# A change to a kernel

A Trainium2 kernel in raw Bass. Each change is traced through the code before it is run; then its result is given, and at the end why.

## The inputs

From the reference program:

~~~python
D_MODEL = 1024
BATCH = 1
SEQ = 512
DEPTH = 2
N_GROUPS = 4
GROUP_WIDTH = D_MODEL // N_GROUPS
D_MIX = N_GROUPS * GROUP_WIDTH
HEAD_DIM = 64
CHUNK = 64
EPS = 1e-6
MASK_VALUE = -1e30
MIN_POS = 1e-30
HA = GROUP_WIDTH // HEAD_DIM
DK_A = HEAD_DIM
DV_A = HEAD_DIM
HB = GROUP_WIDTH // HEAD_DIM
DK_B = HEAD_DIM // 2
DV_B = HEAD_DIM
GLA_GATE_RANK = 16
GLA_GATE_NORMALIZER = 16.0
HC = GROUP_WIDTH // HEAD_DIM
MLA_Q_RANK = 256
MLA_KV_RANK = 128
MLA_NOPE = 64
MLA_ROPE = 32
MLA_V = HEAD_DIM
ROPE_THETA = 10000.0
Q_BLOCK = 128
HD = GROUP_WIDTH // HEAD_DIM
DK_D = HEAD_DIM
DV_D = HEAD_DIM
GDN_CONV = 4
D_FF = 2816
FFN_CONV = 3
IN_SPLITS = (
    HA * DK_A, HA * DK_A, HA * DV_A, HA * DV_A,
    HB * DK_B, HB * DK_B, HB * DV_B, GLA_GATE_RANK, HB * DV_B,
    MLA_Q_RANK, MLA_KV_RANK, MLA_ROPE,
    HD * DK_D, HD * DK_D, HD * DV_D, HD, HD, HD * DV_D,
)
D_IN = sum(IN_SPLITS)
N_A_LAYERS = DEPTH // 2
N_B_LAYERS = DEPTH - N_A_LAYERS
MAIN_W = (3 * D_MODEL) // 4
def setup_inputs(seed=0):
    out = dict(first_inputs(seed))
    for name, value in second_inputs(seed + 1).items():
        if name != "x":
            out[name + "_2"] = value
    return out
def setup_inputs(seed=0):
    import zlib
    import numpy as np
    out = dict(_drawn_inputs(seed))
    spreads = {}
    factors = {'mla_q_norm_g': 2.733,
     'mem_2': 2.969,
     'a_norm_2': 8.0,
     'a_q_norm_2': 8.0,
     'a_k_norm_2': 8.0,
     'a_lambda_q1_2': 8.0,
     'a_lambda_k1_2': 6.183,
     'a_lambda_k2_2': 5.481,
     'a_subln_2': 8.0,
     'kv_norm_2': 8.0,
     'b_norm_2': 8.0,
     'mem_norm_2': 8.0,
     'mem_w_kv_2': 2.918,
     'mem_q_norm_2': 8.0,
     'mem_k_norm_2': 8.0}
    for name, (base, spread) in spreads.items():
        noise = np.random.default_rng([zlib.crc32(name.encode()), seed]).standard_normal(out[name].shape)
        drawn = base * np.exp(spread * noise) if base else spread * noise
        out[name] = jnp.asarray(drawn.astype(out[name].dtype))
    for name, factor in factors.items():
        out[name] = (out[name] * factor).astype(out[name].dtype)
    return out
~~~

## The kernel

This version passes the check below. Parts that the changes do not touch are left out, as marked.

~~~python
import numpy as np
import concourse.bass as bass
from concourse import mybir
from contextlib import ExitStack
F32 = mybir.dt.float32
F32R = mybir.dt.float32r
BF16 = mybir.dt.bfloat16
ACT = mybir.ActivationFunctionType
ALU = mybir.AluOpType
AX = mybir.AxisListType
P = 128
S = 512
D = 1024
KD = D // P
TT = S // P
DEPTH = 2
HEAD = 64
CH = 64
NCH = S // CH
# ... lines 20 to 26 left out
RING = 4
ARENA = 56
class Plan:
    def __init__(self):
        self.blocks = []
        self.units = []
        self.first = {}
# ... lines 34 to 48 left out
    def slots(self):
# ... lines 50 to 128 left out
def laid_out(plan, sources):
    out = np.zeros((plan.slots, P, SLOT_BLOCKS * P), np.float32)
    for b, block in enumerate(plan.blocks):
# ... lines 132 to 141 left out
for _n, _w in (("ident", P), ("ones", P), ("blk64", P), ("tri", P), ("until", CH),
               ("strict", CH), ("upper", CH), ("eye", P), ("blk16", CH), ("off32", CH), ("causal", P), ("sbmask", P), ("ropem", P), ("ropep", P),
               ("levels", 7 * CH), ("decay", 8 * CH), ("hm2", 2), ("hm4", 4), ("eps", 1), ("inv", 1), ("cosm", S), ("sinm", S)):
# ... lines 145 to 156 left out
def constants():
# ... lines 158 to 164 left out
    put("ident", i == j)
# ... lines 166 to 171 left out
    put("eye", np.eye(P))
    put("upper", np.where(r > s, NEG, 0.0))
    put("blk16", r // 16 == s // 16)
    put("off32", (r // 32 == s // 32) & (r // 16 != s // 16))
    put("causal", np.where(j > i, NEG, 0.0))
# ... lines 177 to 188 left out
    t = np.arange(S)[None, :]
    put("levels", np.tile(np.concatenate(level_masks(), axis=1), (2, 1)))
    put("decay", np.tile(np.concatenate(decay_sums(), axis=1), (2, 1)))
# ... lines 192 to 197 left out
    ang = np.arange(S, dtype=np.float32)[:, None] * inv[None, :]
    cm, sm = np.ones((96, S)), np.zeros((96, S))
# ... lines 200 to 252 left out
class Order:
    def __init__(self, eng, sem):
        self.eng, self.sem, self.count = eng, sem, {}
    def __call__(self, ins, sem=None):
        sem = sem or self.sem
# ... lines 258 to 263 left out
class Chain:
    def __init__(self, order):
        self.order, self.last = order, None
# ... lines 267 to 270 left out
    def __call__(self, ins, sem=None):
        sem = sem or self.order.sem
# ... lines 273 to 280 left out
class Banks:
    def __init__(self, banks, ready, used):
        self.banks, self.ready, self.used = banks, ready, used
        self.filled = self.taken = 0
# ... lines 285 to 296 left out
class Ring:
    def __init__(self, banks, ready, emptied):
        self.banks, self.ready, self.done = banks, ready, emptied
        self.filled = 0
# ... lines 301 to 310 left out
    def emptied(self, eng, n):
        eng.wait_ge(self.free(n), n // len(self.banks) + 1)
class Chip:
    SIGNALS = ("vec_step act_step pool_step dense_ready dense_used t_ready t_used v_ready v_used o_ready o_used  "
               "const_in ones_in x_in x2_in small_in conv_ready sig_ready sq_ready rstd_ready kn_ready y_ready  "
               "soft_ready lg_ready state_ready gate_ready q_ready s_ready h_ready res_ready conv2_ready gelu_ready  "
               "up_ready prod_ready sums_ready negm_ready p_ready w_ready hi_ready lo_ready part_used x_hi x_lo  "
               "f_ready ln_ready kd_ready xl_ready cut_ready silu_ready pt_ready l_ready sum_ready r_ready a_ready  "
               "rope_ready tab_ready stored mem_ready d_ready").split()
    DELTA_SIGNALS = ("log_ready dcum_ready decay_ready kb_ready nt_ready nf_ready x16_ready inv_ready kt_ready xt_ready  "
                     "nlg_ready lgt_ready emptied0 emptied1 emptied2 emptied3 emptied4 emptied5").split()
    def __init__(self, nc, ctx):
# ... lines 323 to 328 stand in the diff
        def sb(name, cols):
            tensor = ctx.enter_context(nc.sbuf_tensor(name, [P, cols], F32))
            bases[name] = nc.sbuf_base - 4 * cols
            return tensor
        self.ring = sb("ring", RING * SLOT_BLOCKS * P)
        self.xT = sb("xT", KD * S)
        self.hT = sb("hT", KD * S)
        self.oT = sb("oT", KD * S)
        self.const = sb("const", CONST_COLS)
        self.small = sb("small", max(DEPTH * SMALL_COLS, SMALL2_COLS))
        self.lbt = sb("lbt", 4 * DEPTH)
        self.lbc = sb("lbc", 4)
        self.arena = sb("arena", ARENA * S)
        self.stat = sb("stat", 64)
        self.eye_b, self.causal_b = (ctx.enter_context(nc.sbuf_tensor(n, [P, P], BF16))[:, :] for n in ("eye_b", "causal_b"))
        self.banks = ctx.enter_context(nc.psum_tensor("banks", [P, 8 * 512], F32))
        self.psum = [self.banks[:, 512 * i:512 * (i + 1)] for i in range(8)]
        rounded = lambda name, n: [nc.alloc_sbuf_tensor_at(f"{name}_r{i}", [P, S], F32R, offset=bases[name] + 4 * S * i)[:, :]
                                   for i in range(n)]
        self.hT_r, self.oT_r, self.arena_r = rounded("hT", KD), rounded("oT", KD), rounded("arena", ARENA)
        same = lambda name: nc.alloc_sbuf_tensor_at(f"{name}_r", [P, CONST[name][1]], F32R, offset=bases["const"] + 4 * CONST[name][0])[:, :]
        self.decay_r, self.eye_r, self.upper_r = same("decay"), same("eye"), same("upper")
    def x(self, k):
        return self.xT[:, k * S:(k + 1) * S]
    def h(self, k):
        return self.hT[:, k * S:(k + 1) * S]
    def o(self, k):
        return self.oT[:, k * S:(k + 1) * S]
    def t(self, i, n=1):
        return self.arena[:, i * S:(i + n) * S]
# ... lines 359 to 364 left out
    def c(self, name):
        o, w = CONST[name]
        return self.const[:, o:o + w]
# ... lines 368 to 373 left out
        self.V = Banks(self.psum[4:6], self.sem("v_ready"), self.sem("v_used"))
        self.O = Banks(self.psum[6:8], self.sem("o_ready"), self.sem("o_used"))
        two = lambda i: self.banks[:, 512 * i:512 * (i + 2)].rearrange("p (b c) -> p b c", b=2)
        self.G = Banks([two(4), two(6)], self.sem("v_ready"), self.sem("v_used"))
    def sem(self, name):
        return self.flags[name]
    def finish(self, also=()):
        numbers = [s.num for s in self.flags.values()]
        self.nc.gpsimd.sem_clear(range(min(numbers), max(numbers) + 1))
        self.flags, self.spare = self.spare, self.flags
        if also:
            numbers = [s.num for s in also]
# ... lines 386 to 393 stand in the diff
        return self.chip.ring[:, at:at + n * P]
    def load(self, sp, i):
        at = i % RING * SLOT_BLOCKS * P
        sp.dma_start(self.chip.ring[:, at:at + SLOT_BLOCKS * P], self.slot_of(i)).then_inc(self.chip.w_loaded[i % RING], 16)
# ... lines 398 to 405 stand in the diff
            sp.wait_ge(self.chip.sem("lo_ready"), split.last_chunk(last) + 1)
            at = b * SLOT_BLOCKS * P
            sp.dma_start(self.chip.ring[:, at:at + SLOT_BLOCKS * P], self.slot_of(self.plan.slots + b)).then_inc(
# ... lines 409 to 415 stand in the diff
                if split and split.last_chunk(i - RING) is not None:
                    sp.wait_ge(self.chip.sem("lo_ready"), split.last_chunk(i - RING) + 1)
                else:
                    sp.wait_ge(self.chip.sem("dense_ready"), min(self.free_after[i] + ahead, u1 - 1) - u0 + 1)
# ... lines 420 to 427 stand in the diff
class Split:
    def __init__(self, chip, stream, u0, u1, tiles, group=0):
        self.chip, self.stream, self.tiles = chip, stream, tiles
        units = stream.plan.units
        b, end = units[u0][1], units[u1 - 1][1] + units[u1 - 1][2]
        self.chunks = []
        while b < end:
            n = min(SPLIT_BLOCKS, end - b, SLOT_BLOCKS - b % SLOT_BLOCKS)
            self.chunks.append((b, n))
            b += n
        self.chunks[0:2 * group] = self.chunks[0:2 * group:2] + self.chunks[1:2 * group:2]
        self.chunk_of = {b + i: (c, i) for c, (b, n) in enumerate(self.chunks) for i in range(n)}
        self.used, inner = [], 0
        for b, n in self.chunks:
            last = max(u for u in range(u0, u1) if units[u][1] < b + n)
            if units[last][1] + units[last][2] == b + n:
                self.used.append((last, "dense_ready", last - u0 + 1))
            else:
                inner += 1
                self.used.append((last, "part_used", inner))
        self.hi_made = self.lo_made = 0
# ... lines 449 to 458 left out
    def scalar_chunks(self, act, count):
        for c in range(self.hi_made, count):
# ... lines 461 to 466 left out
            act.activation(hi, self.stream.block(b, n), ACT.Copy).then_inc(self.chip.sem("hi_ready"), 1)
# ... lines 468 to 487 left out
def hi_part(chip, act, k, src, hi):
    act.activation(hi, src, ACT.Copy).then_inc(chip.sem("x_hi"), 1)
# ... lines 490 to 503 left out
def split_product_steps(chip, pe, split, u, rhs, each=None):
    _, b0, nk = split.stream.plan.units[u]
# ... lines 506 to 514 left out
def product_steps(chip, pe, stream, u, rhs, m=P, each=None):
    _, b0, nk = stream.plan.units[u]
# ... lines 517 to 530 left out
def dense_evac(chip, act, ops):
    bank = chip.dense.take(act)
    for i, (func, scale, dst, rows) in enumerate(ops):
        ins = act.activation(dst, bank[rows, :], func, scale=scale)
        if i == len(ops) - 1:
            ins.then_inc(chip.sem("dense_used"), 1)
class Meanwhile:
    def __init__(self, chip, stream, u0, u1, evac, rhs):
        self.chip, self.stream, self.u0, self.u1, self.evac, self.rhs = chip, stream, u0, u1, evac, rhs
        self.made = self.emptied = u0
        self.walk = None
    def steps(self, pe):
        for u in range(self.u0, self.u1):
            for k in product_steps(self.chip, pe, self.stream, u, self.rhs):
                if k == self.stream.plan.units[u][2] - 1:
# ... lines 546 to 576 left out
def gather_square(chip, vec, v, k, sq, total, before=0):
# ... lines 578 to 580 left out
def gathered_sum(chip, pe, sq, total, before=0):
# ... lines 582 to 585 left out
def gathered_rstd(chip, act, order, r, sums=0):
    act.wait_ge(chip.sem("sums_ready"), sums + 2)
    order(act.activation(r, chip.psum[NORM_BANK], ACT.Ln, bias=chip.c("eps"), scale=1.0 / D))
    order(act.activation(r, r, ACT.Exp, scale=-0.5), chip.sem("rstd_ready"))
def norm_sum(chip, pe, i, sq, width=S):
# ... lines 591 to 595 left out
def norm_rstd(chip, act, order, n, r, count=KD, size=D, width=S):
    act.wait_ge(chip.sem("sums_ready"), (n + 1) * count)
    order(act.activation(r, chip.psum[NORM_BANK][:, 0:width], ACT.Ln, bias=chip.c("eps"), scale=1.0 / size))
    order(act.activation(r, r, ACT.Exp, scale=-0.5), chip.sem("rstd_ready"))
def rstd(chip, act, order, dst, bank, size, done, bias="eps"):
    order(act.activation(dst, bank, ACT.Ln, bias=chip.c(bias)[0:dst.shape[0]], scale=1.0 / size), chip.sem("t_used"))
    order(act.activation(dst, dst, ACT.Exp, scale=-0.5), done)
GROUP = 3
class Arrival:
    def __init__(self, chip, split, u0, gain, hi, lo, r, sq=None, added=None, plain=None):
        self.plain = plain
        self.chip, self.split, self.units = chip, split, [split.stream.plan.units[u] for u in range(u0, u0 + GROUP)]
        self.gain, self.hi, self.lo, self.r, self.sq, self.added = gain, hi, lo, r, sq, added
        self.last = u0 + GROUP - 1
    def tensor(self, pe):
        chip = self.chip
# ... lines 612 to 620 left out
    def scalar(self, act, a):
        chip, split, sq = self.chip, self.split, self.sq
        split.scalar_chunks(act, GROUP)
        for k in range(KD):
            if self.added:
                act.wait_ge(chip.sem("res_ready"), k + 1)
            act.activation(self.hi(k), chip.x(k), ACT.Copy, scale=self.gain(k)).then_inc(chip.sem("x_hi"), 1)
# ... lines 628 to 633 left out
            if self.plain:
                act.activation(self.plain(k), chip.x(k), ACT.Copy, scale=self.gain(k)).then_inc(chip.sem("f_ready"), 1)
# ... lines 636 to 640 left out
        chip, split = self.chip, self.split
# ... lines 642 to 671 left out
def input_stage(chip, stream, l, added):
    nc = chip.nc
    chip.start(dense=7)
# ... lines 675 to 681 left out
    with nc.Block() as block:
        @block.sync
        def _(sp):
            stream.loads(sp, u0, u1, split)
        @block.scalar
        def _(act):
            a = Order(act, chip.sem("act_step"))
            arrival.scalar(act, a)
            for i in range(len(dst) + 1):
                if i < len(dst):
                    split.scalar(act, u0 + i)
                if 0 <= i - 1 < 6:
                    act.wait_ge(chip.sem("dense_used"), i + 1)
                    act.activation(cv[i - 1], raw[i - 1], ACT.Copy, scale=chip.s("conv_d", 4 * (i - 1) + 3)).then_inc(chip.sem("cut_ready"), 1)
                if 7 <= i < len(dst):
                    act.wait_ge(chip.sem("dense_used"), i + 1)
                    act.activation(chip.t(DZS + i - 7), dst[i], ACT.Sigmoid)
                if 0 <= i - 3 < 6:
                    act.wait_ge(chip.sem("conv_ready"), i - 2)
                    act.activation(raw[i - 3], cv[i - 3], ACT.Sigmoid).then_inc(chip.sem("sig_ready"), 1)
                if 0 <= i - 4 < 4:
                    act.wait_ge(chip.sem("silu_ready"), i - 3)
# ... lines 704 to 709 stand in the diff
                pool.wait_ge(chip.sem("rstd_ready"), 1)
            for k in range(KD):
                pool.wait_ge(chip.sem("f_ready"), k + 1)
                pool.tensor_tensor(chip.h(k), chip.h(k), r, ALU.mult).then_inc(chip.sem("pool_step"), 1)
        @block.vector
        def _(vec):
            v = Order(vec, chip.sem("vec_step"))
            free = Chain(v)
            free(vec.tensor_copy(chip.lbc[:, :], chip.lbt[:, 4 * l:4 * l + 4]))
            arrival.vector(vec, v)
            for i in range(len(dst) + 1):
# ... lines 721 to 724 left out
                if 0 <= i - 2 < 6:
# ... lines 726 to 728 left out
                    for j in range(1, 4):
                        v(vec.scalar_tensor_tensor(cv[n][:, j:], raw[n][:, :S - j], w(3 - j), cv[n][:, j:], ALU.mult, ALU.add),
# ... lines 731 to 741 left out
    chip.finish()
# ... lines 743 to 746 left out
def delta_stage(chip, stream):
# ... lines 748 to 751 left out
    for i in range(2):
        evac.append([(ACT.Copy, 1.0, chip.t(AI + i), ALL)])
    for i in range(2):
        evac.append([(ACT.Copy, 1.0, chip.t(AQ + i), ALL), (ACT.Sigmoid, 1.0, chip.t(AQS + i), ALL)])
# ... lines 756 to 782 left out
    pair_view = lambda t0: chip.arena[:, t0 * S:(t0 + 2) * S]
    col = lambda x: slice(x * CH, (x + 1) * CH)
    half = lambda e: slice(64 * e, 64 * e + 64)
    nlg = pair_view(35).rearrange("p (x e c) -> p x e c", x=8, e=2)
    tokens = lambda t0: pair_view(t0).rearrange("p (e t h c) -> p t e h c", e=2, t=TT, h=2)
    last_col = lambda zz: chip.oT[:, 0:2 * S].rearrange("p (h t z c) -> p z t h c", h=2, t=TT, z=2)[:, zz, :, :, CH - 1:CH].broadcast_to(
# ... lines 789 to 792 left out
    with nc.Block() as block:
        @block.sync
        def _(sp):
            stream.loads(sp, u0, u1)
        @block.tensor
        def _(pe):
# ... lines 799 to 806 left out
            def turned(name, src):
                bank = fill(name)
                for t in range(TT):
                    ins = pe.transpose(bank[:, t * P:(t + 1) * P], src[:, t * P:(t + 1) * P], chip.c("ident"))
                made(ins)
            def product(name, e, lhsT, rhs):
                bank = fill(f"{name}{e}")
                for x in range(8):
                    for zz in range(2):
                        r = rhs[half(zz), half(zz)] if rhs is IDENT else rhs[e][half(zz), col(x)]
                        ins = pe.matmul(bank[half(zz), col(x)], lhsT[e][half(zz), col(x)], r, start=True, stop=True)
                made(ins)
            def gram(names, left, right):
                banks = [fill(n) for n in names]
                for t in range(TT):
                    for h in range(2):
                        for zz in range(2):
                            c = 2 * t + zz
                            for e in range(2):
                                ins = pe.matmul(banks[e][half(zz), col(2 * t + h)], left[h][half(e), col(c)], right[h][half(e), col(c)],
# ... lines 827 to 829 left out
            def crossed(names, left, right):
                banks = [fill(n) for n in names]
                for x in range(8):
                    for e in range(2):
                        for zz in range(2):
                            ins = pe.matmul(banks[zz][half(e), col(x)], left[e][half(zz), col(x)], right[e][half(zz), col(x)],
# ... lines 836 to 838 left out
            IDENT = chip.c("ident")
# ... lines 840 to 861 left out
            for e in range(2):
# ... lines 863 to 865 left out
                made(pe.matmul(x8(bank), chip.eye_r, chip.upper_r.unsqueeze(1).broadcast_to([P, 8, CH]), start=False, stop=True))
# ... lines 867 to 951 left out
            for c in range(1, NCH - 1):
# ... lines 953 to 958 left out
                for h in range(2):
                    for e in range(2):
                        ins = pe.matmul(bank[half(e), col(h)], PT[zz][half(e), col(2 * t + h)], STATE[zz][half(e), col(2 * t + h)],
# ... lines 962 to 966 left out
            for x in range(8):
                t, h = x // 2, x % 2
                for zz in range(2):
                    for e in range(2):
                        ins = pe.matmul(outs[zz][half(e), col(x)], STATE[zz][half(e), col(x)], QE[h][half(e), col(2 * t + zz)],
# ... lines 972 to 976 left out
            for x in range(8):
                for zz in range(2):
                    for e in range(2):
                        ins = pe.matmul(banks[e][half(zz), col(x)], WT[zz][half(e), col(x)], STATE[zz][half(e), col(x)],
# ... lines 981 to 985 left out
            for x in range(8):
                for e in range(2):
                    for zz in range(2):
                        ins = pe.matmul(outs[zz][half(e), col(x)], VN[e][half(zz), col(x)], AT[e][half(zz), col(x)],
# ... lines 990 to 998 left out
        def _(act):
            a = Order(act, chip.sem("act_step"))
            def empty(name, dst, func=ACT.Copy, scale=1.0, view=lambda bank: bank):
                act.activation(dst, view(ring.full(act, at[name])), func, scale=scale).then_inc(ring.free(at[name]), 1)
            def rstd_of(name, dst, size):
                act.activation(dst, ring.full(act, at[name]), ACT.Ln, bias=chip.c("eps"), scale=1.0 / size).then_inc(ring.free(at[name]), 1)
                ring.emptied(act, at[name])
                act.activation(dst, dst, ACT.Exp, scale=-0.5).then_inc(chip.sem("rstd_ready"), 1)
# ... lines 1007 to 1013 left out
            a(act.activation(beta, beta, ACT.Exp, scale=-1.0), chip.sem("log_ready"))
# ... lines 1015 to 1028 left out
            for h in range(2):
                empty(f"eb{h}", EB[h], ACT.Exp, scale=-1.0)
            meanwhile.scalar(act, 1)
            for e in range(2):
                act.activation(N[e], ring.full(act, at[f"n{e}"]), ACT.Copy).then_inc(chip.sem("nf_ready"), 1)
# ... lines 1034 to 1062 left out
        def _(vec):
# ... lines 1064 to 1092 left out
            for i, (x, scale) in enumerate(((k[0], 1.0), (k[1], 1.0), (q[0], HEAD ** -0.5), (q[1], HEAD ** -0.5))):
                vec.wait_ge(chip.sem("rstd_ready"), i + 1)
                free(stt(x, x, scale, RN[(2, 3, 0, 1)[i]], ALU.mult, ALU.mult), chip.sem("kn_ready"))
# ... lines 1096 to 1143 left out
            for zz in range(2):
                eye = chip.c("levels")[:, 0:CH].unsqueeze(1).unsqueeze(1).broadcast_to([P, TT, 2, CH])
                free(tt(ED[zz].rearrange("p (t h c) -> p t h c", t=TT, h=2), last_col(zz), eye, ALU.mult))
# ... lines 1147 to 1192 left out
    chip.finish()
def gla_stage(chip, stream, group, names, evac, work):
# ... lines 1195 to 1235 left out
    with nc.Block() as block:
        @block.sync
        def _(sp):
            stream.loads(sp, u0, u1)
        @block.tensor
        def _(pe):
            if not hgrn:
                product(chip, pe, stream, u0, lambda k: chip.t(MISC)[0:16, :])
            for j in range(nj):
                bank = chip.T.fill(pe)
                for t in range(TT):
                    ins = pe.transpose(bank[:, t * P:(t + 1) * P], vT[j][:, t * P:(t + 1) * P], chip.c("ident"))
# ... lines 1248 to 1263 left out
            def decays(half, between):
                for quad in range(2):
# ... lines 1266 to 1268 left out
                    for i in range(2):
                        for part in (LF_HI, LF_LO):
                            for z in range(2):
                                c = 4 * quad + 2 * i + z
                                at = (c // 2) * P
                                ins = pe.matmul(banks[z][:, 256 * i:256 * (i + 1)], part[parity(c), at:at + P],
                                                chip.decay_r[parity(c), 256 * half:256 * (half + 1)],
# ... lines 1276 to 1284 left out
            for t in range(TT):
                ins = pe.transpose(bank[:, t * P:(t + 1) * P], F1[:, t * P:(t + 1) * P], chip.c("ident"))
# ... lines 1287 to 1293 left out
            for t in range(TT):
                ins = pe.transpose(bank[:, t * P:(t + 1) * P], D[:, KE, t * P:(t + 1) * P], chip.c("ident"))
# ... lines 1296 to 1350 left out
        def _(act):
            a = Order(act, chip.sem("act_step"))
            act.preload_act_table_set(EXP_LN)
            if hgrn:
                act.wait_ge(chip.sem("f_ready"), 2)
                act.activation(F1, F1, ACT.Ln).then_inc(chip.sem("ln_ready"), 1)
                act.activation(F2, F2, ACT.Ln, scale=2.0 ** 60).then_inc(chip.sem("ln_ready"), 1)
# ... lines 1358 to 1364 left out
            for j in range(nj):
                bank = chip.T.full(act, VT + j).rearrange("p (t h d) -> p t h d", t=TT, h=2)
                act.activation(V_TOK[:, :, 2 * j:2 * j + 2, :], bank, ACT.Copy).then_inc(chip.sem("t_used"), 1)
            if not hgrn:
                meanwhile.scalar(act, 1)
            act.activation(LF_HI, chip.T.full(act, LFT), ACT.Copy).then_inc(chip.sem("hi_ready"), 1)
            if not hgrn:
                meanwhile.scalar(act, 1)
            def exponentials(first, half):
                lv = slice(0, 4) if half == 0 else slice(4, 8)
                for quad in range(2):
                    for z in range(2):
                        bank = chip.T.full(act, first + 2 * quad + z)
                        dst = D[:, lv, 4 * CH * quad:4 * CH * (quad + 1)].rearrange("p l (i z c) -> p l i z c", i=2, z=2)[:, :, :, z, :]
                        act.activation(dst, bank.rearrange("p (i l c) -> p l i c", i=2, l=4), ACT.Exp,
                                       scale=1.0 if hgrn else 1.0 / 16.0).then_inc(chip.sem("t_used"), 1)
            exponentials(E_EARLY, 1)
            meanwhile.scalar(act, 1)
            act.activation(KD_TOK, chip.T.full(act, KDT), ACT.Copy).then_inc(chip.sem("t_used"), 1)
# ... lines 1384 to 1388 left out
            for j in range(nj):
                act.activation(R[j], chip.T.full(act, NORM + j), ACT.Ln, bias=chip.c("eps"), scale=1.0 / 64.0).then_inc(chip.sem("t_used"), 1)
                act.wait_ge(chip.sem("t_used"), NORM + j + 1)
                act.activation(R[j], R[j], ACT.Exp, scale=-0.5).then_inc(chip.sem("rstd_ready"), 1)
# ... lines 1393 to 1473 left out
    chip.finish()
class Unit:
    def __init__(self, pairs, keys, values, rows, cols, mask=None, first=False, last=False, dst=None, lam=None, scale=1.0):
        self.pairs, self.keys, self.values, self.rows, self.cols = pairs, keys, values, rows, cols
        self.mask, self.first, self.last, self.dst, self.lam, self.scale = mask, first, last, dst, lam, scale
        self.needs = ()
class Attention:
    def __init__(self, chip, units, banks, work, stat, negated=False):
        self.chip, self.units, self.negated = chip, units, negated
        self.scores = Banks(banks, chip.sem("s_ready"), chip.sem("p_ready"))
        wide = max(len(u.pairs) for u in units)
        self.prob = [[chip.t(work + wide * i + j) for j in range(wide)] for i in range(4)]
        n = work + 4 * wide
        self.probT = [chip.t(n), chip.t(n + 1)]
        self.end = n + 2
        assert self.end <= ARENA
        self.stat = stat
        self.lag = 2
        self.sub, n = [], 0
        for u in units:
            self.sub.append(n)
            n += len(u.pairs)
# ... lines 1496 to 1498 left out
    def tensor(self, pe, meanwhile=None):
        chip, n = self.chip, len(self.units)
        evacs = []
        for i in range(n + self.lag + 2):
            if meanwhile:
                meanwhile.tensor(pe, i)
            if i < n:
# ... lines 1506 to 1514 left out
                for bank in banks if masked else ():
                    pe.matmul(bank[:, u.keys - P:u.keys], chip.eye_b, u.mask, start=False, stop=True).then_inc(chip.sem("s_ready"), 1)
            if 0 <= i - self.lag - 1 < n:
# ... lines 1518 to 1520 left out
                for b in range(u.keys // P):
                    ins = pe.transpose(bank[:, b * P:(b + 1) * P], self.prob[(i - self.lag - 1) % 4][0][:, b * P:(b + 1) * P], chip.c("ident"))
# ... lines 1523 to 1536 left out
        chip, n = self.chip, len(self.units)
# ... lines 1538 to 1544 left out
    def exponentials(self, act, c, i):
        chip, u = self.chip, self.units[i]
        for j in range(len(u.pairs)):
# ... lines 1548 to 1551 left out
            c(act.activation(self.prob[i % 4][j][:, 0:u.keys], bank[:, 0:u.keys], ACT.Exp, bias=self.col("max", s),
                             scale=-1.0 if self.negated else u.scale, accum_out=self.col("sum", s)), chip.sem("p_ready"))
            yield True
    def rest_scalar(self, act, c, i):
        chip, n = self.chip, len(self.units)
        if 0 <= i - self.lag - 1 < n:
            u = self.units[i - self.lag - 1]
            c.turn()
            c(act.activation(self.probT[(i - self.lag - 1) % 2][:, 0:u.keys], chip.T.take(act)[:, 0:u.keys], ACT.Copy), chip.sem("t_used"))
            yield True
        if 0 <= i - self.lag - 2 < n and self.units[i - self.lag - 2].last:
            u = self.units[i - self.lag - 2]
            c.turn()
            c(act.activation(u.dst, chip.O.take(act), ACT.Copy), chip.sem("o_used"))
# ... lines 1566 to 1575 left out
    def maxima(self, vec, c, i):
        chip, u = self.chip, self.units[i]
        tt, stt, ts = vec.tensor_tensor, vec.scalar_tensor_tensor, vec.tensor_scalar
        for j in range(len(u.pairs)):
# ... lines 1580 to 1595 left out
            c(ts(self.col("max", s), self.col("inv", s), -u.scale, None, ALU.mult), chip.sem("negm_ready"))
            yield True
    def weights(self, vec, c, i):
        chip, u, w = self.chip, self.units[i], self.prob[i % 4]
# ... lines 1600 to 1620 left out
def latent_stage(chip, stream):
# ... lines 1622 to 1626 left out
    meanwhile = Meanwhile(chip, stream, ub, u1, [[(ACT.Copy, 1.0, part, ALL)] for part in PART], lambda k: chip.o(2 + k))
# ... lines 1628 to 1632 left out
    scale = 96 ** -0.5
    units = []
    for ht in range(2):
        for hp in range(2):
            h = 2 * ht + hp
            for t in range(TT):
                keys = (t + 1) * P
                units.append(Unit([(QH[h][0:96, t * P:keys], KH[h][0:96, 0:keys])], keys,
                                  (lambda b, h=h: V_TOK[:, b, h, :]), slice(64 * hp, 64 * hp + 64), slice(t * P, keys),
                                  mask=chip.c("causal"), first=hp == 0 and t == 0, last=hp == 1 and t == TT - 1,
                                  dst=chip.o(4 + ht), scale=scale))
    attn = Attention(chip, units, chip.psum[4:6], 29, STAT)
    paced = lambda **does: Later(range(99)).on(**{n: (lambda job, f=f: f()) for n, f in does.items()})
    with nc.Block() as block:
        @block.sync
        def _(sp):
            stream.loads(sp, uq, u1, ahead=2)
        @block.tensor
        def _(pe):
# ... lines 1652 to 1664 left out
            b0 = stream.plan.units[uq + 8][1]
            stream.arrived(pe, b0)
            for half in range(2):
                bank = chip.dense.fill(pe)
                for i in range(2):
                    t = 2 * half + i
# ... lines 1671 to 1680 left out
        def _(act):
# ... lines 1682 to 1688 left out
            for h in range(4):
                a(act.activation(QH[h][0:96, :], chip.dense.take(act)[0:96, :], ACT.Copy), chip.sem("dense_used"))
                a.tell(chip.sem("rope_ready"))
            for h in range(4):
                a(act.activation(KH[h][0:64, :], chip.dense.take(act)[0:64, :], ACT.Copy), chip.sem("dense_used"))
                if h == 0:
                    a(act.activation(KH[0][64:96, :], misc[64:96, :], ACT.Copy))
                    a.tell(chip.sem("rope_ready"))
            for half in range(2):
                bank = chip.dense.take(act).rearrange("p (t h d) -> p t h d", t=2, h=4)
                a(act.activation(V_TOK[:, 2 * half:2 * half + 2, :, :], bank, ACT.Copy), chip.sem("dense_used"))
# ... lines 1700 to 1726 left out
    chip.finish()
def out_stage(chip, stream):
# ... lines 1729 to 1732 left out
    with nc.Block() as block:
        @block.sync
        def _(sp):
            stream.loads(sp, u0, u1)
# ... lines 1737 to 1756 left out
    chip.finish()
    return chip.h, lambda k: chip.s("post_mix", k), r
def glu_stage(chip, stream, added, late_dram=None):
    nc = chip.nc
    chip.start(dense=7)
# ... lines 1762 to 1770 left out
    with nc.Block() as block:
        @block.sync
        def _(sp):
            if late_dram is not None:
                sp.dma_start(chip.small[:, 0:LATE_FIRST], late_dram[:, 0:LATE_FIRST]).then_inc(chip.sem("small_in"), 16)
            stream.loads(sp, u0, u1, split)
# ... lines 1777 to 1789 left out
        def _(act):
# ... lines 1791 to 1802 left out
            for k in range(KD):
# ... lines 1804 to 1806 left out
                act.activation(chip.h(k), bank, ACT.Copy).then_inc(chip.sem("dense_used"), 1)
            gathered_rstd(chip, act, a, r, KD)
        @block.vector
        def _(vec):
# ... lines 1811 to 1813 left out
            for j in range(NFF + 2):
                if j < NFF:
# ... lines 1816 to 1820 left out
                    v(stt(c[:, 1:], g[:, :S - 1], w(1), c[:, 1:], ALU.mult, ALU.add))
                    v(stt(c[:, 2:], g[:, :S - 2], w(0), c[:, 2:], ALU.mult, ALU.add), chip.sem("conv2_ready"))
# ... lines 1823 to 1833 left out
    chip.finish(chip.w_loaded)
# ... lines 1835 to 1851 left out
def jobs_of(stream, u0, u1):
    name = lambda u: stream.plan.units[u][0]
# ... lines 1854 to 1858 left out
def late_project_stage(chip, stream, kind, layer, small_dram, pos_dram, mem_dram, work, added):
    nc = chip.nc
    chip.start(dense=6)
    chip.T = Banks(chip.psum[6:7], chip.sem("t_ready"), chip.sem("t_used"))
# ... lines 1863 to 1885 left out
    name = lambda u: stream.plan.units[u][0]
    with nc.Block() as block:
        @block.sync
        def _(sp):
            if diff:
                sp.dma_start(POS.bitcast(mybir.dt.int32), pos_dram).then_inc(chip.sem("x_in"), 16)
# ... lines 1892 to 1895 left out
            stream.loads(sp, u0, u1, split)
        @block.tensor
        def _(pe):
            arrival.tensor(pe)
            for j, job in enumerate(jobs):
                n = name(job[0])
                if j == GROUP:
                    pe.wait_ge(chip.sem("rstd_ready"), 1)
                    bank = chip.T.fill(pe)
                    for t in range(TT):
                        ins = pe.transpose(bank[:, t * P:(t + 1) * P], r[:, t * P:(t + 1) * P], chip.c("ident"))
# ... lines 1907 to 1917 left out
            for u in range(cut, u1):
# ... lines 1919 to 1921 left out
                else:
                    b0 = stream.plan.units[u][1]
# ... lines 1924 to 1932 left out
        def _(act):
# ... lines 1934 to 1937 left out
            for u in range(u0, u1):
                n = name(u)
                if u < cut:
                    split.scalar(act, u + 1 if n[0] == "v" else u)
                    if later and n[-1] != "b":
                        k = later.pop(0)
                        act.activation(h_b(k)[0], chip.x(k), ACT.Copy, scale=chip.s("b_norm", k)).then_inc(chip.sem("x_hi"), 1)
# ... lines 1945 to 1959 left out
        def _(vec):
            v = Order(vec, chip.sem("vec_step"))
            tt, stt, ts = vec.tensor_tensor, vec.scalar_tensor_tensor, vec.tensor_scalar
            def tables():
                vec.wait_ge(chip.sem("x_in"), 16)
# ... lines 1965 to 1995 left out
            def empty(u):
# ... lines 1997 to 2001 left out
                elif n[0] == "v":
                    i, half = int(n[1]), n[-1] == "b"
                    for t in range(2):
                        v(ts(VT[:, 2 * half + t, 256 * i:256 * i + 256], bank[:, 256 * t:256 * t + 256], token_rstd(chip, 2 * half + t),
                             None, ALU.mult), chip.sem("dense_used") if t else None)
                else:
                    base = LQM if n[:2] == "qm" else LQ if n[0] == "q" else LK
                    scale = HEAD ** -0.5 if not diff and n[0] == "q" and n[:2] != "qm" else 1.0
                    v(stt(chip.t(base + int(n[-1])), bank, scale, r, ALU.mult, ALU.mult), chip.sem("dense_used"))
# ... lines 2011 to 2038 left out
    chip.finish()
LAMBDA_INIT = 0.8 - 0.6 * float(np.exp(-0.3 * 0))
def token_major_steps(chip, pe, split, u, h):
    b0, _ = split.stream.plan.units[u][1:]
# ... lines 2043 to 2060 left out
def empty_values(chip, act, VT, name):
    i, half = int(name[1]), name[-1] == "b"
    bank = chip.dense.take(act)
    for t in range(2):
        ins = act.activation(VT[:, 2 * half + t, 256 * i:256 * i + 256], bank[:, 256 * t:256 * t + 256], ACT.Copy,
                             scale=token_rstd(chip, 2 * half + t))
    ins.then_inc(chip.sem("dense_used"), 1)
class Later:
    def __init__(self, jobs):
        self.jobs, self.next = jobs, 0
# ... lines 2071 to 2086 left out
def late_prepare_stage(chip, stream, layer, work):
# ... lines 2088 to 2100 left out
    with nc.Block() as block:
        @block.sync
        def _(sp):
            stream.loads(sp, u0, u1, split)
# ... lines 2105 to 2173 left out
    chip.finish()
def memory_units(chip, dst):
# ... lines 2176 to 2178 left out
    for h in range(4):
        rows = slice(64 * (h % 2), 64 * (h % 2) + 64)
        for t in range(TT):
            pairs = [(chip.t(LQM + h // 2)[rows, t * P:(t + 1) * P], KM[rows, h // 2, :])]
            units.append(Unit(pairs, MEM, (lambda b, h=h: VM[:, b, h * HEAD:(h + 1) * HEAD]), rows,
                              slice(t * P, (t + 1) * P), first=h % 2 == 0 and t == 0, last=h % 2 == 1 and t == TT - 1,
                              dst=dst(h // 2), scale=HEAD ** -0.5))
# ... lines 2186 to 2189 left out
def diff_units(chip):
    VT = chip.t(LV, 6).rearrange("p (t c) -> p t c", t=TT)
    units = []
    for h in range(6):
        for t in range(TT):
# ... lines 2195 to 2199 left out
            units.append(Unit(pairs, keys, (lambda b, h=h: VT[:, b, h * P:(h + 1) * P]), ALL, slice(t * P, keys), mask=chip.causal_b,
# ... lines 2201 to 2203 left out
class Pace:
    def __init__(self, steps, over, **does):
        self.steps, self.over, self.does = steps, over, does
# ... lines 2207 to 2214 left out
def diff_stage(chip, stream, layer, work):
# ... lines 2216 to 2218 left out
    ug = stream.plan.first["g0"]
# ... lines 2220 to 2231 left out
    chip.T = Banks(chip.psum[2:3], chip.sem("t_ready"), chip.sem("t_used"))
    chip.O = Banks(chip.psum[6:7], chip.sem("o_ready"), chip.sem("o_used"))
    attn = Attention(chip, diff_units(chip), chip.psum[3:6] + chip.psum[7:8], LCOS, chip.stat, negated=True)
    ready_chunks = lambda steps: min(len(split.chunks), v_chunks + 4 + steps // 4)
    with nc.Block() as block:
        @block.sync
        def _(sp):
            stream.loads(sp, u0, u1, split)
# ... lines 2240 to 2265 left out
        def _(act):
            a = Order(act, chip.sem("act_step"))
            def gates(steps):
                split.scalar_chunks(act, ready_chunks(steps))
                for g in range(gates.done, steps // KD):
# ... lines 2271 to 2274 left out
                    a(act.activation(sig, chip.t(LG8 + g), ACT.Tanh, scale=0.5), chip.sem("sig_ready"))
# ... lines 2276 to 2279 left out
            for i in range(n):
# ... lines 2281 to 2286 left out
                if i % 5 == 4:
                    for half in ("", "b"):
                        empty_values(chip, act, VT, f"v{i // 5}{half}")
# ... lines 2290 to 2328 left out
    chip.finish()
# ... lines 2330 to 2332 left out
def stick_stage(chip, work):
# ... lines 2334 to 2344 left out
    with nc.Block() as block:
        @block.tensor
        def _(pe):
            banks = {}
            def scores(s):
# ... lines 2350 to 2352 left out
                for i, (b, at) in enumerate(STICK_PARTS[g]):
                    for h, rows in enumerate(head_rows):
                        pe.matmul(bank[:, h, at:at + S - b * P], k[rows, b * P:(b + 1) * P], q[rows, b * P:S],
# ... lines 2356 to 2375 left out
            def values(s):
# ... lines 2377 to 2380 left out
                for i, (b, at) in enumerate(STICK_PARTS[g]):
                    for h, rows in enumerate(head_rows):
                        ins = pe.matmul(banks["o"][rows, b * P:S], VT[:, b, (2 * p + h) * HEAD:(2 * p + h + 1) * HEAD],
                                        A[s % 2][:, h, at:at + S - b * P], start=g == 0 and i == 0, stop=g == 2, skip_group_check=True)
# ... lines 2385 to 2397 left out
        def _(act):
            act.preload_act_table_set(EXP_LN)
            act.activation(IDENT, chip.c("ident"), ACT.Copy).then_inc(chip.sem("hi_ready"), 1)
            act.activation(MASK, chip.c("sbmask"), ACT.Copy).then_inc(chip.sem("hi_ready"), 1)
            for s in range(n + 2):
# ... lines 2403 to 2419 left out
                if s >= 4 and s % 3 == 1:
                    p = s // 3 - 1
                    act.activation(chip.h(p), chip.O.take(act), ACT.Copy).then_inc(chip.sem("o_used"), 1)
# ... lines 2423 to 2455 left out
    chip.finish()
def late_out_stage(chip, stream, kind, work, out):
    nc = chip.nc
    chip.start()
    chip.dense = Banks(chip.psum[0:2] + chip.psum[4:8], chip.sem("dense_ready"), chip.sem("dense_used"))
# ... lines 2461 to 2468 left out
    first = [stream.plan.units[u] for u in range(u0, u0 + GROUP)]
    with nc.Block() as block:
        @block.sync
        def _(sp):
            stream.loads(sp, u0, u1, split)
            if diff:
                stream.next_loads(sp, split)
            else:
                for k in range(KD):
                    sp.wait_ge(chip.sem("res_ready"), k + 1)
                    sp.dma_start(out[:, k * S:(k + 1) * S], chip.x(k)).then_inc(chip.sem("stored"), 16)
# ... lines 2480 to 2543 left out
    chip.finish(chip.w_loaded)
def late_layer(chip, kind, layer, small_dram, pos_dram, mem_dram, w_dram, first_slot, added=None, out=None):
    plan = late_plan(kind)
    stream = Stream(chip, plan, lambda i: w_dram[first_slot + i, :, :])
    stream.kind = kind
    work = 38
    late_project_stage(chip, stream, kind, layer, small_dram, pos_dram, mem_dram, work, added)
    if kind == "diff":
        diff_stage(chip, stream, layer, work)
    else:
        late_prepare_stage(chip, stream, layer, work)
        stick_stage(chip, work)
    late_out_stage(chip, stream, kind, work, out)
def setup_stage(chip, stream, const_dram, x_dram, lb_dram, small_dram):
    nc = chip.nc
    LB = chip.t(0)[:, 0:4]
    M, SUM, BIG = chip.t(0)[:, 4:6], chip.t(0)[:, 6:8], chip.t(0)[:, 8:10]
    sq = [chip.t(1), chip.t(2)]
    table = chip.lbt[:, :].rearrange("p (l s) -> p l s", l=DEPTH)
# ... lines 2563 to 2602 stand in the diff
            for k in range(KD):
                norm_sum(chip, pe, k, sq)
        @block.vector
        def _(vec):
            v = Order(vec, chip.sem("vec_step"))
            tt = vec.tensor_tensor
            vec.wait_ge(chip.sem("small_in"), 16)
            v(tt(M, LB[:, 0:2], LB[:, 2:4], ALU.max))
            v(tt(LB[:, 0:2], LB[:, 0:2], M, ALU.subtract))
            v(tt(LB[:, 2:4], LB[:, 2:4], M, ALU.subtract), chip.sem("y_ready"))
            vec.wait_ge(chip.sem("soft_ready"), 1)
            v(tt(SUM, LB[:, 0:2], LB[:, 2:4], ALU.add))
            v(vec.reciprocal(SUM, SUM))
            v(vec.memset(table[:, 0, 0:2], 0.0))
# ... lines 2617 to 2623 stand in the diff
        chip = Chip(nc, ctx)
        chip.start()
# ... lines 2626 to 2632 stand in the diff
            evac_b = [[(ACT.Copy, 32 ** -0.5, chip.t(BQ), ALL)], [(ACT.Copy, 1.0, chip.t(BK), ALL)]]
            evac_b += [[(ACT.Copy, 1.0, chip.t(BV + i), ALL)] for i in range(2)]
            evac_b += [[(ACT.Copy, 1.0, chip.t(BG + i), ALL), (ACT.Sigmoid, 1.0, chip.t(BGS + i), ALL)] for i in range(2)]
            evac_c = [[(ACT.Copy, 1.0, chip.t(t), ALL)] for t in (CQ, CQ + 1, CKV)]
            gla_stage(chip, stream, 0, ("bq", "bv1"), evac_b[:4], D2)
            gla_stage(chip, stream, 1, ("cq0", "bg1"), evac_c + evac_b[4:], D2)
            evac_out = [[(ACT.Copy, 1.0, chip.h(k), ALL)] for k in range(KD)]
            gla_stage(chip, stream, 2, ("gk", f"outad{KD - 1}"), evac_out, CKV + 1)
            latent_stage(chip, stream)
            added = out_stage(chip, stream)
            added = glu_stage(chip, stream, added, a_small2 if l == DEPTH - 1 else None)
        late_layer(chip, "diff", 0, a_small2, a_pos, a_mem, a_w, DEPTH * plan.slots, added)
        late_layer(chip, "stick", 1, a_small2, a_pos, a_mem, a_w, DEPTH * plan.slots + late_plan("diff").slots, None, out)
FIRST_WEIGHTS = ("w_in", "gla_w_gk2", "mla_w_uq", "mla_w_ukv", "w_out", "ffn_w_gate", "ffn_w_up", "ffn_w_down")
def arrays_for(a):
    plan = layer_plan()
    features = lambda x: np.ascontiguousarray(x.T.reshape(KD, P, -1).transpose(1, 0, 2).reshape(P, -1))
    w1 = [laid_out(plan, {n: a[n][l] for n in FIRST_WEIGHTS}) for l in range(DEPTH)]
# ... lines 2651 to 2655 left out
    return {
# ... lines 2657 to 2662 left out
        "positions": np.ascontiguousarray(np.broadcast_to(a["positions_2"][0][None, :], (P, S))),
        "memory": features(a["mem_2"][0]),
    }
def kernel(**inputs):
# ... lines 2667 to 2671 left out
    out = nc.dram_tensor("y_features", (P, KD * S), F32, kind="ExternalOutput").ap()
    hybrid_network(nc, *args, out)
    y = run_bass_kernel_spmd(nc, [arrays], core_ids=[0]).results[0]["y_features"]
    return np.ascontiguousarray(y.reshape(P, KD, S).transpose(2, 1, 0).reshape(1, S, D))
~~~

## The check

Each version is built for the chip and then run in the instruction-level simulator with its race detector on. The run must end, and the outputs must be finite and agree with the reference within bounds. A version can fail by a data race, a semaphore race, a deadlock, NaN or inf, wrong values, a read of memory that it has not written, or a refusal by the build. The simulator fills memory that was never written with NaN and refuses most reads of bytes that still belong to an earlier tile.

## Change 1, to the kernel above

~~~diff
--- before.py
+++ after.py
@@ -323,6 +323,7 @@
         self.nc = nc
         self.small_at = 0
         self.w_loaded = [ctx.enter_context(nc.semaphore(f"w_loaded{b}")) for b in range(RING)]
+        self.const_loaded = ctx.enter_context(nc.semaphore("const_loaded"))
         sems = lambda names, s: {n: ctx.enter_context(nc.semaphore(f"{n}_{s}")) for n in names}
         self.flags, self.spare = sems(self.SIGNALS + self.DELTA_SIGNALS, 0), sems(self.SIGNALS, 1)
         bases = {}
@@ -386,8 +387,8 @@
             self.nc.gpsimd.sem_clear(range(min(numbers), max(numbers) + 1))
             self.nc.all_engine_barrier()
 class Stream:
-    def __init__(self, chip, plan, slot_of):
-        self.chip, self.plan, self.slot_of = chip, plan, slot_of
+    def __init__(self, chip, plan, slot_of, loaded=0):
+        self.chip, self.plan, self.slot_of, self.loaded = chip, plan, slot_of, loaded
         self.free_after = {i + RING: plan.last_unit_of(i) for i in range(plan.slots - RING)}
     def block(self, b, n=1):
         at = (b // SLOT_BLOCKS % RING * SLOT_BLOCKS + b % SLOT_BLOCKS) * P
@@ -398,8 +399,6 @@
     def first_loads(self, sp):
         for i in range(RING):
             self.load(sp, i)
-        for b in range(RING):
-            sp.wait_ge(self.chip.w_loaded[b], 16)
     def next_loads(self, sp, split):
         for b in range(RING):
             last = max(i for i in range(self.plan.slots) if i % RING == b)
@@ -409,7 +408,7 @@
                 self.chip.w_loaded[b], 16)
         for b in range(RING):
             loads = sum(1 for i in range(RING, self.plan.slots) if i % RING == b)
-            sp.wait_ge(self.chip.w_loaded[b], 16 * (loads + 1))
+            sp.wait_ge(self.chip.w_loaded[b], 16 * (self.loaded + loads + 1))
     def loads(self, sp, u0, u1, split=None, ahead=0):
         for i in range(RING, self.plan.slots):
             if u0 <= self.free_after[i] < u1:
@@ -420,8 +419,8 @@
                 self.load(sp, i)
     def arrived(self, pe, b):
         i = b // SLOT_BLOCKS
-        if i >= RING:
-            pe.wait_ge(self.chip.w_loaded[i % RING], 16 * (i // RING))
+        if i // RING + self.loaded > 0:
+            pe.wait_ge(self.chip.w_loaded[i % RING], 16 * (i // RING + self.loaded))
     def units(self, *names):
         return self.plan.first[names[0]], self.plan.first[names[-1]] + 1
 SPLIT_BLOCKS = 4
@@ -704,6 +703,13 @@
                     if added and i == 4:
                         act.wait_ge(chip.sem("sums_ready"), KD)
                     act.activation(sq[i - 4], cv[i - 4], ACT.Square).then_inc(chip.sem("sq_ready"), 1)
+            if l == 0:
+                act.wait_ge(chip.const_loaded, 48)
+                a(act.activation(chip.decay_r, chip.c("decay"), ACT.Copy))
+                a(act.activation(chip.eye_b, chip.c("ident"), ACT.Copy))
+                a(act.activation(chip.causal_b, chip.c("causal"), ACT.Copy, scale=-1.0))
+                a(act.activation(chip.eye_r, chip.c("eye"), ACT.Copy))
+                a(act.activation(chip.upper_r, chip.c("upper"), ACT.Copy))
         @block.gpsimd
         def _(pool):
             if added:
@@ -2563,40 +2569,30 @@
     with nc.Block() as block:
         @block.sync
         def _(sp):
-            half = KD // 2 * S
             (o1, w1), o2, o3 = CONST["ones"], CONST["hm2"][0], CONST["cosm"][0]
             for a, b in ((o1, o1 + w1), (o2, o3)):
                 sp.dma_start(chip.const[:, a:b], const_dram[:, a:b]).then_inc(chip.sem("ones_in"), 16)
-            sp.dma_start(chip.xT[:, 0:half], x_dram[:, 0:half]).then_inc(chip.sem("x_in"), 16)
-            sp.dma_start(chip.xT[:, half:], x_dram[:, half:]).then_inc(chip.sem("x2_in"), 16)
+            for k in range(0, KD, 2):
+                sp.dma_start(chip.xT[:, k * S:(k + 2) * S], x_dram[:, k * S:(k + 2) * S]).then_inc(chip.sem("x_in"), 16)
             sp.dma_start(LB, lb_dram).then_inc(chip.sem("small_in"), 16)
             for l in range(DEPTH):
                 at = l * SMALL_COLS
                 sp.dma_start(chip.small[:, at:at + SMALL_COLS], small_dram[l, :, :]).then_inc(chip.sem("mem_ready"), 16)
+            stream.first_loads(sp)
             for a, b in ((0, o1), (o1 + w1, o2), (o3, CONST_COLS)):
-                sp.dma_start(chip.const[:, a:b], const_dram[:, a:b]).then_inc(chip.sem("const_in"), 16)
-            sp.wait_ge(chip.sem("const_in"), 48)
+                sp.dma_start(chip.const[:, a:b], const_dram[:, a:b]).then_inc(chip.const_loaded, 16)
             sp.wait_ge(chip.sem("mem_ready"), 16 * DEPTH)
-            stream.first_loads(sp)
         @block.scalar
         def _(act):
             a = Order(act, chip.sem("act_step"))
             act.preload_act_table_set(EXP_LN)
             act.wait_ge(chip.sem("ones_in"), 32)
-            act.wait_ge(chip.sem("x_in"), 16)
             for k in range(KD):
-                if k == KD // 2:
-                    act.wait_ge(chip.sem("x2_in"), 16)
+                act.wait_ge(chip.sem("x_in"), 16 * (k // 2 + 1))
                 norm_square(chip, act, k, chip.x(k), sq)
             norm_rstd(chip, act, a, 0, chip.t(X_RSTD))
             act.wait_ge(chip.sem("y_ready"), 1)
             act.activation(LB, LB, ACT.Exp).then_inc(chip.sem("soft_ready"), 1)
-            act.wait_ge(chip.sem("const_in"), 48)
-            a(act.activation(chip.decay_r, chip.c("decay"), ACT.Copy))
-            a(act.activation(chip.eye_b, chip.c("ident"), ACT.Copy))
-            a(act.activation(chip.causal_b, chip.c("causal"), ACT.Copy, scale=-1.0))
-            a(act.activation(chip.eye_r, chip.c("eye"), ACT.Copy))
-            a(act.activation(chip.upper_r, chip.c("upper"), ACT.Copy))
         @block.tensor
         def _(pe):
             pe.wait_ge(chip.sem("ones_in"), 32)
@@ -2617,7 +2613,7 @@
             v(tt(table[:, 1, 0:2], LB[:, 2:4], SUM, ALU.mult))
             for l in range(DEPTH):
                 v(vec.tensor_scalar(table[:, l, 2:4], table[:, l, 0:2], -1.0, 1.0, ALU.mult, ALU.add))
-    chip.finish(chip.w_loaded)
+    chip.finish()
 def hybrid_network(nc, a_const, a_x, a_lb, a_small1, a_w, a_small2, a_pos, a_mem, out):
     plan = layer_plan()
     with ExitStack() as ctx:
@@ -2626,7 +2622,7 @@
         setup_stage(chip, Stream(chip, plan, lambda i: a_w[i, :, :]), a_const, a_x, a_lb, a_small1)
         added = None
         for l in range(DEPTH):
-            stream = Stream(chip, plan, lambda i, l=l: a_w[l * plan.slots + i, :, :])
+            stream = Stream(chip, plan, lambda i, l=l: a_w[l * plan.slots + i, :, :], loaded=1 if l == 0 else 0)
             chip.small_at = l * SMALL_COLS
             input_stage(chip, stream, l, added)
             delta_stage(chip, stream)
~~~

### Trace

1. Hunks in order.
- `Chip.__init__`: a new semaphore `const_loaded`, allocated after `w_loaded` and before the flag sets.
- `Stream.__init__`: a field `loaded`.
- `first_loads`: the four waits on `w_loaded[b]` for 16 go away.
- `next_loads`: the target becomes `16 * (self.loaded + loads + 1)`.
- `arrived`: the wait runs if `i // RING + self.loaded > 0`, for `16 * (i // RING + self.loaded)`.
- `input_stage`, scalar: for `l == 0`, a wait for `const_loaded` 48 and five copies to `decay_r`, `eye_b`, `causal_b`, `eye_r`, `upper_r`.
- `setup_stage`, sync: x arrives in four DMAs of 2 × 512 columns, all on `x_in`. Weights go before the constants, which count on `const_loaded`. The wait for 48 is gone.
- `setup_stage`, scalar: waits for `16 * (k // 2 + 1)` on `x_in`, and the five copies are gone.
- End of setup: `chip.finish()` no longer clears `w_loaded`.
- `hybrid_network`: `loaded=1` for l = 0, else 0.

2. Weight counts. Can the first layer read a slot before it lands? Setup issues slots 0..3, each raising its own `w_loaded[b]` from 0 to 16. With `loaded=1`, `arrived` for slot 0 waits for 16, slot 3 for 16 on semaphore 3, slot 4 for 32 on semaphore 0, and slot 9 for 16·(2+1)=48 on semaphore 1. Slot 1 gives 16, slot 5 gives 32 and slot 9 gives 48, so the counts fit.

3. Two loads in flight on one `w_loaded[b]`? `loads` issues slot i only after `dense_ready` or `lo_ready` for the last use of slot i − 4. A product on that slot follows `arrived`, so load i − 4 has its full 16 before load i is issued. The entry to the split chunks stands in left-out lines (449 to 466); whether they call `arrived` cannot be read here, and no verdict is drawn from them.

4. Clears. `finish` clears from the lowest to the highest number of `self.flags`. Could that range cover `w_loaded` or `const_loaded`, whose DMAs may still be in flight? The line `self.flags, self.spare = sems(...,0), sems(...,1)` comes after both allocations, so with consecutive numbers both stand below either range. Setup calls `finish()` with no `also`, hence `w_loaded` keeps its 16.

5. Layer 0 to layer 1. `glu_stage` ends with `chip.finish(chip.w_loaded)`. Before that `next_loads` waits for 16·(1 + loads + 1) per slot: one setup load, the in-layer ones, and the next layer's first. For a slot with 12 in-layer loads, 14·16=224 increments meet a target of 224. The clear then follows complete loads. Layer 1 has `loaded=0`, so slots 0..3 need no wait and slot 4 waits for 16. The late streams use the default 0 too. This closes by the count.

6. Constants. Who reads the late ranges before 48? The early ranges are `ones` and from `hm2` to just before `cosm`, which include `eps` and `inv`. Setup's norm reads `ones` and `eps`, covered by `ones_in` 32. The printed part of `input_stage` reads `eps` and `chip.s("conv_d", ...)`; the latter is in `small`, covered by SP's wait for `mem_ready` 32. Scalar waits for all 48 on `const_loaded` inside that block, and the later stages that use `ident`, `decay_r` or `upper_r` come after the block and `finish`. All three constant DMAs together give exactly 48, so that wait can be met by nothing less than all of them.

7. The moved copies. The engine is ScalarE, SBUF to SBUF, with the same operands as before. `decay_r` is written in place over `decay` and is read first in the later `gla_stage`. Each copy goes through `a`, which counts on `act_step`, the same `Order` that `arrival.scalar` is given. Nothing printed in the input stage touches these bytes on another engine.

8. Setup's other waits. The removed 48 wait protected only the copies and the block's end; step 6 replaces both. `small_in` still has one DMA and one wait for 16. `mem_ready` is awaited at its full 32. `LB` is in `chip.t(0)`, the weights in `ring`: no overlap.

9. The x loads. Before, `x_in` and `x2_in` had one DMA each, awaited at 16. Now k = 0 (columns 0..1023), 2, 4 and 6 each issue a DMA on `x_in`, with no wait between issues, so four are in flight. Scalar at k = 0 waits for 16, at k = 2 for 32, at k = 4 for 48, and at k = 6 for 64. Is the first 16 necessarily that of the first DMA?

10. The tiles have 128 partitions, so each DMA runs on 16 engines, each posting +1 when its own share lands. With engine 15 behind, DMA 0 may have given 15 while DMA 1's engine 0 gives one more: `x_in` is 16, and the share of DMA 0 on engine 15 has not landed. The Trainium skill's DMA page states exactly this: with two DMAs in flight on one semaphore, the wait for 16·(k+1) can pass before DMA k has landed, and it asks for one semaphore per in-flight slot. Issue from the one SP queue does not help, since the same page says completion is not FIFO per issuing engine.

11. What rides on it? `norm_square(chip, act, k, chip.x(k), sq)` reads x(0) after `x_in >= 16`. Only the wait for 64 at k = 6 is the full sum; those for 16, 32 and 48 can be met by increments of different DMAs. The other shared semaphores of this block, `ones_in` (32 of 32) and `const_loaded` (48 of 48), are awaited only at the total, so they do not have this fault.

12. Weighing. The weight counters, the clears and the moved copies hold in the printed lines. The intermediate waits on `x_in` are ambiguous by their form on every schedule, and stand at the first reads of the kernel. The same place also leaves x(0) unordered with its DMA, but the wait itself is what is met first, so a semaphore race is forecast. The remaining doubt is whether the detector treats DMAs of one queue as ordered.

Verdict before the run: it fails with a semaphore race (chance of passing: 12 in 100).

### Result

The version failed with a semaphore race.

~~~text
SemaphoreRace: Activation (I-149) waits for semaphore $118 x_in_0 >= 16, which can be met by SP (I-129) (incremented it to 16) and also by SP (I-132) (incremented it to 64): on hardware the wait may pass after either.
~~~

## Trying a fix

Step 10 found it. Activation (I-149) waits for `x_in_0 >= 16`; SP (I-129) brings the count to 16, and SP (I-132), which brings it to 64, can supply increments too. Each of the four x loads needs its own semaphore, awaited at 16.

~~~diff
--- before.py
+++ after.py
@@ -2567,4 +2567,5 @@
     sq = [chip.t(1), chip.t(2)]
     table = chip.lbt[:, :].rearrange("p (l s) -> p l s", l=DEPTH)
+    x_loaded = [chip.sem(name) for name in ("x_in", "x2_in", "const_in", "stored")]
     with nc.Block() as block:
         @block.sync
@@ -2574,5 +2575,5 @@
                 sp.dma_start(chip.const[:, a:b], const_dram[:, a:b]).then_inc(chip.sem("ones_in"), 16)
             for k in range(0, KD, 2):
-                sp.dma_start(chip.xT[:, k * S:(k + 2) * S], x_dram[:, k * S:(k + 2) * S]).then_inc(chip.sem("x_in"), 16)
+                sp.dma_start(chip.xT[:, k * S:(k + 2) * S], x_dram[:, k * S:(k + 2) * S]).then_inc(x_loaded[k // 2], 16)
             sp.dma_start(LB, lb_dram).then_inc(chip.sem("small_in"), 16)
             for l in range(DEPTH):
@@ -2589,5 +2590,5 @@
             act.wait_ge(chip.sem("ones_in"), 32)
             for k in range(KD):
-                act.wait_ge(chip.sem("x_in"), 16 * (k // 2 + 1))
+                act.wait_ge(x_loaded[k // 2], 16)
                 norm_square(chip, act, k, chip.x(k), sq)
             norm_rstd(chip, act, a, 0, chip.t(X_RSTD))
~~~

Each x semaphore now gets one DMA's 16 and is awaited at 16, so no other load can meet the wait. `const_in` and `stored` have no other use in the printed setup lines, and `finish` clears them with the rest. No semaphore is added. The remaining risk is a fault hidden so far: constants and weights in flight across the block's end, or left-out split lines that read a slot too early. Chance of passing: 81 in 100.

The patched version passed the check.

The pass confirms that four x loads can stay in flight once each has its own semaphore; the patched version was not run on a chip. The patch cures the fault and adds no order: four DMAs, Scalar starting after the first quarter, weights ahead of the constants and the moved copies all remain. It gives up nothing of the change except the single shared count.

## Why change 1 failed

The rule that decides is in the Trainium skill's DMA page: the engines of a DMA finish independently, so two DMAs in flight on one semaphore can meet an intermediate wait before the earlier one has fully landed. Before the change each half of x had its own semaphore, `x_in` or `x2_in`, with one DMA, awaited at its whole total of 16.

A chip could be harmed (not run): `norm_square` could read part of `chip.x(0)` before it lands, and the RMS statistic would be wrong.

The trace in hindsight. The forecast was right, and steps 9 and 10 decided it. Step 6 says that the printed part of `input_stage` reads `eps`, but no printed line of that stage does. The helper `gathered_rstd` reads it, and a call to such a helper would have to stand in left-out lines. Step 11 lists the other shared semaphores as `ones_in` and `const_loaded`, but `mem_ready` is shared too: two DMAs raise it, and SP awaits it only at its total of 32, as step 8 says. The count in step 5 holds: the target is 16·(1 + 12 + 1) = 224 and the loads are 1 + 12 + 1 = 14. Its account of the handover to layer 1 rests on a `next_loads` call in `glu_stage` that is left out. Step 7 on `decay_r` agrees with the printed lines: `delta_stage` comes earlier, but its printed lines read only `eye_r` and `upper_r` of the rounded constants. Step 12's doubt about one queue is settled for this wait: the detector does not take the increments of these DMAs as ordered. The patched version passes with the weight counts, the clears and the moved copies as the change left them.

To carry over. When a change puts several DMAs on one semaphore, compare every wait with the total that the semaphore reaches if every DMA that can be issued before the wait passes has landed. A wait for less than that total does not show which transfer has landed, whatever queue issued them, unless the increments beyond it are ordered after those that it counts.
